# A change to a kernel

A Trainium2 kernel in Tile. Each change is traced through the code before it is run; then its result is given, and at the end why.

## The inputs

From the reference program:

~~~python
D_MODEL = 1024
BATCH = 1
SEQ = 1024
DEPTH = 1
DEC_BATCH = 1
DEC_SEQ = 64
PAST_LEN = 1024
CHUNK = 64
N_PREV_CHUNKS = 8
BAND_PAST = N_PREV_CHUNKS * CHUNK
BAND = BAND_PAST + CHUNK
HEAD_DIM = 64
H_A = 8
H_B = 8
WIDTH_A = H_A * HEAD_DIM
WIDTH_B = H_B * HEAD_DIM
MIX_WIDTH = WIDTH_A + WIDTH_B
IN_COLS = 3 * WIDTH_A + 3 * WIDTH_B + H_B
REL_CLIP = 128
Q_BLOCK = 128
N_MEM = 256
H_M = 4
HEAD_DIM_M = D_MODEL // H_M
D_FF = 2816
CONV_W = 3
EPS = 1e-6
kernel_name = "hybrid_chunk_band_fox_stream_step"
_drawn_inputs = setup_inputs
def setup_inputs(seed: int = 0) -> dict:
    key = jax.random.key(seed)
    ks = jax.random.split(key, 32)
    f32 = jnp.float32
    L = DEPTH
    la = min(BAND_PAST, PAST_LEN)
    def nrm(k, shape, scale=1.0):
        return jax.random.normal(k, shape, f32) * scale
    def gain(k, shape):
        return 1.0 + 0.1 * nrm(k, shape)
    return {
        'x_prompt': nrm(ks[0], (BATCH, SEQ, D_MODEL)),
        'x_sample': nrm(ks[1], (DEC_BATCH, DEC_SEQ, D_MODEL)),
        'cache_a_k': nrm(ks[2], (L, DEC_BATCH, la, H_A, HEAD_DIM)),
        'cache_a_v': nrm(ks[3], (L, DEC_BATCH, la, H_A, HEAD_DIM)),
        'cache_b_k': nrm(ks[4], (L, DEC_BATCH, PAST_LEN, H_B, HEAD_DIM)),
        'cache_b_v': nrm(ks[5], (L, DEC_BATCH, PAST_LEN, H_B, HEAD_DIM)),
        'cache_b_logf': jax.nn.log_sigmoid(3.0 + nrm(ks[6], (L, DEC_BATCH, PAST_LEN, H_B))),
        'cache_mem_k': nrm(ks[7], (L, DEC_BATCH, N_MEM, H_M, HEAD_DIM_M)),
        'cache_mem_v': nrm(ks[8], (L, DEC_BATCH, N_MEM, H_M, HEAD_DIM_M)),
        'state_conv': nrm(ks[9], (L, DEC_BATCH, CONV_W - 1, D_FF)),
        'mem_prompt': nrm(ks[10], (BATCH, N_MEM, D_MODEL)),
        'w_in': nrm(ks[11], (L, D_MODEL, IN_COLS), D_MODEL ** -0.5),
        'b_f': 3.0 + 0.1 * nrm(ks[12], (L, H_B)),
        'g_qa': gain(ks[13], (L, HEAD_DIM)),
        'g_ka': gain(ks[14], (L, HEAD_DIM)),
        'rel_bias': nrm(ks[15], (L, H_A, 2 * REL_CLIP + 1), 0.1),
        'g_qb': gain(ks[16], (L, HEAD_DIM)),
        'g_kb': gain(ks[17], (L, HEAD_DIM)),
        'w_o': nrm(ks[18], (L, MIX_WIDTH, D_MODEL), MIX_WIDTH ** -0.5),
        'g_norm1': gain(ks[19], (L, D_MODEL)),
        'g_norm2': gain(ks[20], (L, D_MODEL)),
        'g_mem': gain(ks[21], (L, D_MODEL)),
        'w_mq': nrm(ks[22], (L, D_MODEL, D_MODEL), D_MODEL ** -0.5),
        'w_mkv': nrm(ks[23], (L, D_MODEL, 2 * D_MODEL), D_MODEL ** -0.5),
        'g_mq': gain(ks[24], (L, HEAD_DIM_M)),
        'g_mk': gain(ks[25], (L, HEAD_DIM_M)),
        'w_mo': nrm(ks[26], (L, D_MODEL, D_MODEL), D_MODEL ** -0.5),
        'g_norm3': gain(ks[27], (L, D_MODEL)),
        'w_up': nrm(ks[28], (L, D_MODEL, 2 * D_FF), D_MODEL ** -0.5),
        'w_conv': nrm(ks[29], (L, CONV_W, D_FF), CONV_W ** -0.5),
        'b_conv': nrm(ks[30], (L, D_FF), 0.02),
        'w_down': nrm(ks[31], (L, D_FF, D_MODEL), D_FF ** -0.5),
    }
def setup_inputs(seed=0):
    import zlib
    import numpy as np
    out = dict(_drawn_inputs(seed))
    spreads = {}
    factors = {'cache_b_logf': 2.864,
     'g_qa': 7.228,
     'rel_bias': 8.0,
     'g_norm2': 4.99,
     'g_mq': 4.36,
     'b_conv': 5.477}
    for name, (base, spread) in spreads.items():
        noise = np.random.default_rng([zlib.crc32(name.encode()), seed]).standard_normal(out[name].shape)
        drawn = base * np.exp(spread * noise) if base else spread * noise
        out[name] = __import__('jax').numpy.asarray(drawn.astype(out[name].dtype))
    for name, factor in factors.items():
        out[name] = (out[name] * factor).astype(out[name].dtype)
    return out
~~~

## The kernel

This version passes the check below. Parts that the changes do not touch are left out, as marked.

~~~python
from contextlib import ExitStack
import concourse.bass as bass
import concourse.tile as tile
from concourse import mybir
from concourse._compat import with_exitstack
F32 = mybir.dt.float32
F32R = mybir.dt.float32r
ACT = mybir.ActivationFunctionType
ALU = mybir.AluOpType
AX = mybir.AxisListType
PSUM = bass.MemoryType.PSUM
DRAM = bass.MemoryType.DRAM
P = 128
T = 1024
S = 64
N = T + S
D = 1024
KT = 8
NT = T // P
NF = 22
PAIRS = (0, 1, 2, 3, 4, 5, 6, 7)
SAMPLES = (4, 7, 5, 6, 0, 1, 3, 2)
SLOW = 7
LEFT = (0, 0, 0, 15)
PER = (4, 8, 9, 12, 6, 5, 6, 0, 0)
STAGE, MIXES = 4, 8
EPS = 1e-6
NEG = -1e30
# ... lines 29 to 34 stand in the diff
    act, dve, pool, pe = nc.scalar, nc.vector, nc.gpsimd, nc.tensor
    def f32(ap):
        return ap.bitcast(F32)
    act.preload_act_table_set("natural_log_exp_and_others")
    const = ctx.enter_context(tc.tile_pool(name="const", bufs=1, side="left"))
    dram = ctx.enter_context(tc.tile_pool(name="dram", bufs=1, space=DRAM))
    ident = const.tile([P, P], F32, name="ident")
    pool.memset(ident, 0.0)
    pool.affine_select(out=ident, in_=ident, compare_op=ALU.not_equal, fill=1.0, base=0,
                       pattern=[[-1, P]], channel_multiplier=1)
    gcol = const.tile([P, 4, KT], F32, name="gcol")
# ... lines 46 to 51 left out
    mixd = dram.tile([8, P, T], F32, name="mixd")
    sqk = dram.tile([8, S, 512], F32, name="sqk")
    sv = dram.tile([8, S, P], F32, name="sv")
    rows = dram.tile([8, P, 769], F32, name="rows")
    negc = dram.tile([8, T], F32, name="negc")
    negs = dram.tile([8, N], F32, name="negs")
    def rsq(pl, ms, out, n, rows=P):
        y = pl.tile([rows, n], F32, name="rsq_y", bufs=3)
        a = pl.tile([rows, n], F32, name="rsq_a", bufs=3)
        act.activation(y, ms, ACT.Ln)
        act.activation(y, y, ACT.Exp, scale=-0.5)
        dve.tensor_tensor(a, ms, y, op=ALU.mult)
        dve.scalar_tensor_tensor(a, a, -0.5, y, op0=ALU.mult, op1=ALU.mult)
        dve.scalar_tensor_tensor(out, a, 1.5, y, op0=ALU.add, op1=ALU.mult)
    small = ctx.enter_context(tc.tile_pool(name="small", bufs=1, side="left"))
    rstd1 = small.tile([P, 9], F32, name="rstd1")
    eps1 = small.tile([P, 9], F32, name="eps1")
    ssq = small.tile([P, 9], F32, name="ssq")
    flog = small.tile([P, 9, 8], F32, name="flog")
    ctok = small.tile([P, NT, 8], F32, name="ctok")
    stok = small.tile([P, 4], F32, name="stok")
    msum, rmem, emem = (small.tile([P, 2], F32, name=x) for x in ("msum", "rmem", "emem"))
# ... lines 74 to 80 stand in the diff
    def bank(tag):
        return ps.tile([P, 512], F32, name=tag, bufs=1 if tag in ("tq", "O") else 2)
    left = ExitStack()
    xp = left.enter_context(tc.tile_pool(name="xp", bufs=1, side="left"))
    wp = left.enter_context(tc.tile_pool(name="wp", bufs=1, side="left"))
    x2 = [xp.tile([P, KT, T], F32R, name=f"x{n}") for n in ("hi", "lo")]
    xs = xp.tile([P, KT, 2, S], F32R, name="xs")
    def load_w(p, k):
        nw = 392 if p == 0 else 384
        raw = wp.tile([P, 392], F32, name="wraw", bufs=4)
        nc.sync.dma_start(raw[:, :nw], i["w0"][k] if p == 0 else i["w1"][p - 1, k])
        return raw
    def split_w(p, k, raw):
        nw = 392 if p == 0 else 384
        hi = wp.tile([P, 392], F32R, name="whi", bufs=12)
        lo = wp.tile([P, 392], F32R, name="wlo", bufs=12)
        act.copy(hi[:, :nw], raw[:, :nw])
        e = dve if k % 2 and (p == 0 or k > 3) else pool
        e.tensor_tensor(lo[:, :nw], raw[:, :nw], f32(hi[:, :nw]), op=ALU.subtract)
        return hi, lo
    def split_x(hi, lo, raw, k):
        if k % 2:
            pool.tensor_scalar(hi, raw, gcol[:, 0, k:k + 1], 1.0, op0=ALU.mult, op1=ALU.mult)
        else:
            act.activation(hi, raw, ACT.Copy, scale=gcol[:, 0, k:k + 1])
        dve.scalar_tensor_tensor(lo, raw, gcol[:, 0, k:k + 1], f32(hi), op0=ALU.mult, op1=ALU.subtract)
    def mem_stats():
        for t in range(2):
            xn = wk.tile([P, N], F32, name="s", bufs=4)
# ... lines 110 to 119 left out
    def stats_end(t0, t1):
        ms = wk.tile([P, 9], F32, name="ms1", bufs=2)
# ... lines 122 to 128 left out
            raw = f32(wk.tile([P, 4, 2, P], F32R, name=("pth", "ptl")[z], bufs=2)).rearrange("p k a t -> p k (a t)")
# ... lines 130 to 133 left out
    def split_col(c, k, raw):
        dst = [xs[:, k, a] for a in range(2)] if c == 4 else [a[:, k, c * 256:(c + 1) * 256] for a in x2]
        split_x(*dst, raw[:, k % 4], k)
    def columns(c, z, raw=None):
        raw = raw or load_x(c, z)
# ... lines 139 to 148 left out
        raw = wa.tile([P, T], F32, name="bias", bufs=2)[:, :784].rearrange("p (k c) -> p k c", k=2)
# ... lines 150 to 166 left out
    class Group:
        def __init__(self):
            self.kh = wa.tile([P, 2, 256], F32R, name="kh", bufs=5)
            self.kl = wa.tile([P, 2, 256], F32R, name="kl", bufs=5)
            self.v = wa.tile([P, 2, 2, 2, 64], F32R, name="v", bufs=5)
            self.q = wa.tile([P, 2, 256], F32R, name="q", bufs=2)
    groups = {}
    def squares(src, rows):
        sq = wk.tile([P, 256], F32, name="sq", bufs=2)
# ... lines 176 to 193 left out
    def gained(hi, lo, src, g, rows=slice(0, P)):
        act.activation(hi, src, ACT.Copy, scale=g)
        dve.scalar_tensor_tensor(lo, src[rows], g[rows], f32(hi[rows]), op0=ALU.mult, op1=ALU.subtract)
    def pieces(n, size, one):
# ... lines 198 to 207 left out
    def place(main, subs):
        for n, f in enumerate(main):
            f()
            for at, g in subs:
                if at == n:
                    g()
    def proj(p, t, subs):
# ... lines 215 to 218 left out
        pj = bank("pj")
# ... lines 220 to 223 left out
        raw = wa.tile([P, 256], F32, name="qkraw", bufs=2)
        act.copy(raw, pj[:, 0:256])
        sq = squares(pj[:, 0:256], P)
# ... lines 227 to 236 left out
        def turn():
            tq = bank("tq").rearrange("p (a b) -> p a b", a=4)
# ... lines 239 to 253 left out
    def proj_sample(p, subs):
        nw = 392 if p == 0 else 384
        pj = bank("pj")
# ... lines 257 to 262 left out
        sq = squares(sm[:, 0:256], S)
# ... lines 264 to 299 left out
        for c0 in range(0, 9, 4):
# ... lines 301 to 308 left out
        for n, dst in ((T, negc), (N, negs)):
# ... lines 310 to 346 left out
        def __init__(self, p, g, h):
            self.p, self.g, self.h = p, g, h
            self.lo = max(0, 2 * g - 4) if p < 4 else 0
# ... lines 350 to 388 left out
        def values(self):
            (a0, a1), (b0, b1) = self.window(0), self.window(1)
            blocks = list(range(a0, b1 + 1))
            self.full = [b for b in blocks if b0 <= b <= a1]
            self.last = blocks[-1]
            self.pts = {}
            r = []
            chunks = [blocks[c:c + 4] for c in range(0, len(blocks), 4)]
            for n, ch in enumerate(chunks):
                r += [lambda ch=ch: self.turn(ch, 0), lambda ch=ch: self.turn(ch, 1)]
                if n:
                    r.append(lambda ch=chunks[n - 1]: self.sum(ch))
            return r + [lambda ch=chunks[-1]: self.sum(ch)]
        def turn(self, ch, j):
            if ch[0] not in self.pts:
                hi = wk.tile([P, 4, 2, P], F32R, name="pth", bufs=2)
                lo = wk.tile([P, 4, 2, P], F32R, name="ptl", bufs=2)
# ... lines 406 to 442 left out
    todo, late, turns, ends, extra, held = [], [], [], [], [], []
    def substeps(slow=False):
        sc = todo[0].scores() if todo else []
# ... lines 446 to 449 left out
        first = held[:]
# ... lines 451 to 495 left out
    left = ExitStack()
    mp = left.enter_context(tc.tile_pool(name="mp", bufs=1, side="left"))
    kmd = dram.tile([4, 2, P, 256], F32, name="kmd")
    vmd = dram.tile([2, P, T], F32, name="vmd")
    mem = [mp.tile([P, KT, 256], F32R, name=f"m{n}") for n in ("hi", "lo")]
# ... lines 501 to 503 left out
        raw = wk.tile([P, N], F32, name="s", bufs=4)[:, :1024].rearrange("p (k t) -> p k t", k=4)
# ... lines 505 to 508 left out
        raw = mp.tile([P, 4, 256], F32, name="mwraw", bufs=2)
# ... lines 510 to 512 left out
        raw = wraw[n, y // 2][:, 2 * (y % 2):2 * (y % 2) + 2]
        hi = mp.tile([P, 2, 256], F32R, name="mwhi", bufs=6)
        lo = mp.tile([P, 2, 256], F32R, name="mwlo", bufs=6)
# ... lines 516 to 528 left out
    def mem_end(n, t):
        pj = mpj.pop((n, t))[:, :256]
        kv = mp.tile([P, 256], F32, name="kv", bufs=2)
        kvs[n, t] = kv
        rows_ = slice(t * P, (t + 1) * P)
        cols = slice((n % 4) * 256, (n % 4 + 1) * 256)
        if n < 4:
            ms = mp.tile([P, 1], F32, name="mms", bufs=2)
            r = mp.tile([P, 1], F32, name="mr", bufs=2)
            sq = wk.tile([P, 256], F32, name="sq", bufs=2)
# ... lines 539 to 547 left out
    def mem_turn(n, t):
        kv = kvs.pop((n, t))
        if n < 4:
            tq = bank("PT").rearrange("p (a b) -> p a b", a=4)
# ... lines 552 to 556 left out
    class Sample:
        def __init__(self, p):
            self.p = p
            self.ctx = 512 if p < 4 else T
            self.nc = self.ctx // 512
            self.ck, self.cv = (i["cak"], i["cav"]) if p < 4 else (i["cbk"], i["cbv"])
        def load(self):
            p, n = self.p, self.ctx + S
            self.qd = mq.tile([S, 4, P], F32, name="sqd", bufs=2)
            nc.sync.dma_start(self.qd.rearrange("t h d -> t (h d)"), sqk[p])
            self.vraw = mq.tile([S, 2, 64], F32, name="svn", bufs=2)
            nc.sync.dma_start(self.vraw.rearrange("t h d -> t (h d)"), sv[p])
            b = self.s = wk.tile([P, N], F32, name="s", bufs=4)
            for h in range(2):
                r = slice(h * S, h * S + S)
                if p < 4:
                    nc.sync.dma_start(b[r, :n], toeplitz(2 * p + h, S, n))
                else:
                    nc.sync.dma_start(b[r, :n], negs[2 * (p - 4) + h:2 * (p - 4) + h + 1].broadcast_to([S, n]))
            self.kraw, self.craw, self.kc, self.vc = [], [], {}, []
            for h in range(2):
                raw = mq.tile([P, T], F32, name="kraw", bufs=3)[:, :self.ctx]
                nc.sync.dma_start(raw, self.ck[2 * (p % 4) + h])
                self.kraw.append(raw)
            for c in range(self.nc):
                raw = mq.tile([P, 4, 2, 64], F32, name="vraw", bufs=3)
                nc.sync.dma_start(raw.rearrange("p k h d -> p (k h d)"), self.cv[p % 4, c])
                self.craw.append(raw)
        def prep(self):
# ... lines 586 to 589 left out
            tq = bank("tq").rearrange("p (a b) -> p a b", a=4)
# ... lines 591 to 603 left out
        def splitk(self, h):
            k = self.kraw.pop(0)
            for c in range(self.nc):
                raw = k[:, c * 512:(c + 1) * 512]
                hi = mq.tile([P, 512], F32R, name="kchi", bufs=4)
                lo = mq.tile([P, 512], F32R, name="kclo", bufs=4)
# ... lines 610 to 644 left out
        def turn(self, c):
# ... lines 646 to 648 left out
            rows_, n = (S, 1) if last else (P, 4)
            pt = bank("PT").rearrange("p (a b) -> p a b", a=4)
            hi = wk.tile([P, 4, 2, P], F32R, name="pth", bufs=2)[:, :, c % 2]
            lo = wk.tile([P, 4, 2, P], F32R, name="ptl", bufs=2)[:, :, c % 2]
# ... lines 653 to 657 left out
        def sum(self, c):
            last = c == self.nc
            if c == 0:
                self.op = ps.tile([P, 2, P], F32, name="O", bufs=1).rearrange("p a b -> p (a b)")
            rows_, n = (S, 1) if last else (P, 4)
# ... lines 663 to 668 left out
                t = wk.tile([P, 64], F32, name="st", bufs=2)
# ... lines 670 to 674 left out
        def out(self):
            tq = bank("PT").rearrange("p (a b) -> p a b", a=4)
# ... lines 677 to 681 left out
    for u, (n, t) in enumerate(units):
        for c in range(4):
# ... lines 684 to 697 left out
            line.append(piece)
    line.append(lambda: mem_turn(*units[-1]))
    def step(n, subs):
        weave(line[:n], subs)
        del line[:n]
# ... lines 703 to 709 left out
        step(n, substeps())
    assert not (todo or late or turns or ends)
    heads.close()
    rest = ExitStack()
    mq = rest.enter_context(tc.tile_pool(name="mq", bufs=1, side="right"))
    smix = mq.tile([P, 8, S], F32, name="smix")
    samples = [Sample(p) for p in SAMPLES]
    samples[0].load()
# ... lines 718 to 725 stand in the diff
        def fetch(self):
            while len(self.raws) < 3 and self.n + len(self.raws) < len(srcs):
                raw = self.pl.tile([P, 4, P], F32, name="raw", bufs=3)
                nc.sync.dma_start(raw, srcs[self.n + len(self.raws)])
                self.raws.append(raw)
        def upto(self, n):
            while self.n < min(n, len(srcs)):
                raw = self.raws.pop(0)
                hi = self.pl.tile([P, 4, P], F32R, name="hi", bufs=4)
                lo = self.pl.tile([P, 4, P], F32R, name="lo", bufs=4)
                act.copy(hi, raw)
                pool.tensor_tensor(lo, raw, f32(hi), op=ALU.subtract)
                self.tiles[self.n] = hi, lo
                self.n += 1
                self.fetch()
        def done(self, j):
            self.tiles.pop(j)
            self.upto(j + 5)
    def gemm(out, j, x, c, end):
        c0, cn = CHUNKS[c]
        def piece(k):
            w = stream.tiles[j + k // 4]
            for n, (a, b) in enumerate(SPLIT):
                pe.matmul(out()[:, :cn], w[a][:, k % 4], x[b][k][:, c0:c0 + cn], start=k == 0 and n == 0, stop=k == KT - 1 and n == 2)
            if end and k % 4 == 3:
                stream.done(j + k // 4)
        return [lambda k=k: piece(k) for k in range(KT)]
    class Product:
        def __init__(self, j, x, c, end, tag="pj"):
            self.tag, self.t = tag, None
            self.pieces = gemm(self.out, j, x, c, end)
        def out(self):
            if self.t is None:
                self.t = bank(self.tag)
            return self.t
    mixr = []
    first = [Product(2 * m, mixr, c, c == 2) for m, c in ((0, 0), (0, 1))]
    def parts(pl, name):
        return [[pl.tile([P, N + 4], F32R, name=f"{name}{x}{k}")[:, :N] for k in range(KT)] for x in range(2)]
    def open_left():
        nonlocal stream
        left.close()
        ha = late_left.enter_context(tc.tile_pool(name="ha", bufs=1, side="left"))
        stream = Stream(late_left.enter_context(tc.tile_pool(name="wr", bufs=1, side="left")))
# ... lines 770 to 787 left out
        return ha, [lambda k=k: split_load(k) for k in range(KT)], x
    old, mixes_todo, ha = [], [], None
    todo = first[:]
    for x in range(len(samples) + 1):
        if not line and ha is None:
            ha, mixes_todo, early_x = open_left()
        cur = samples[x] if x < len(samples) else None
        nxt = samples[x + 1] if x + 1 < len(samples) else None
# ... lines 796 to 804 left out
        del line[:PER[x]]
        if ha and not mixes_todo:
            stream.upto(4)
            if todo:
                main = todo.pop(0).pieces
        subs += mixes_todo[:MIXES]
        del mixes_todo[:MIXES]
# ... lines 812 to 817 left out
    for k in range(KT):
        act.copy(mixr[0][k][:, T:N], smix[:, k])
        dve.tensor_tensor(mixr[1][k][:, T:N], smix[:, k], f32(mixr[0][k][:, T:N]), op=ALU.subtract)
    rest.close()
    right.close()
    x1d = dram.tile([8, P, N], F32, name="x1d")
    xd = dram.tile([8, P, N], F32, name="x2d")
    hb = ctx.enter_context(tc.tile_pool(name="hb", bufs=1, side="right"))
    pl = ctx.enter_context(tc.tile_pool(name="pl", bufs=1, side="right"))
    ones = hb.tile([P, P], F32, name="ones")
    dve.memset(ones, 1.0)
    def wide():
        return [[t[:, k] for k in range(KT)] for t in (hb.tile([P, KT, N], F32R, name=x) for x in ("hhi", "hlo"))]
    BUFS = {"qhi": 2, "qlo": 2, "kvraw": 2, "s": 3}
# ... lines 832 to 847 stand in the diff
            if firsts and n == 0:
                xr = early_x
            else:
                nc.sync.dma_start(xr, res[m, :, c0:c0 + cn])
# ... lines 852 to 858 stand in the diff
            nc.sync.dma_start(out[m, :, c0:c0 + cn], xo)
            hi, lo = (nxt[z][m][:, c0:c0 + cn] for z in range(2))
            act.activation(hi, xo, ACT.Copy, scale=gcol[:, gi, m:m + 1])
            dve.scalar_tensor_tensor(lo, xo, gcol[:, gi, m:m + 1], f32(hi), op0=ALU.mult, op1=ALU.subtract)
            if m == 0:
                act.activation(acc[c][:, :cn], xo, ACT.Square, scale=1.0 / 32)
            else:
# ... lines 866 to 873 stand in the diff
    h2 = wide()
    def after_o(c, acc):
        c0, cn = CHUNKS[c]
        st = bank("PT").rearrange("p (t z) -> p t z", z=2)
        for t in range(3):
# ... lines 879 to 885 stand in the diff
    nc.sync.dma_start(gq, i["g_mq"])
    dve.tensor_scalar(gq, gq, 1.0 / 16, None, op0=ALU.mult)
    oT = parts(ha, "a")
    kv, kvraw = {}, {}
    def kv_src(h, what):
        if what[0] == "k":
            return (kmd if what[1] == "P" else i["cmk"])[h].rearrange("d p t -> p d t")
        return (vmd if what[1] == "P" else i["cmv"])[:, :, h * 256:(h + 1) * 256].rearrange("b p d -> p b d")
    def load_kv(h, what):
        kvraw[h, what] = f32(tmp("kvraw", [P, 2, 256]))
        nc.sync.dma_start(kvraw[h, what], kv_src(h, what))
    def split_kv(h, what):
        raw = kvraw.pop((h, what))
        kv[h, what] = [tmp(what + x, [P, 2, 256]) for x in "hl"]
        act.copy(kv[h, what][0], raw)
        pool.tensor_tensor(kv[h, what][1], raw, f32(kv[h, what][0]), op=ALU.subtract)
    class Mem:
        def __init__(self, h, c):
            self.h, self.c = h, c
            self.c0, self.cn = CHUNKS[c]
            self.rows = [min(P, self.cn - t * P) for t in range(3)]
            self.parts = [(0, 384, "P")] if c < 2 else [(0, 256, "P"), (256, 320, "S")]
        def query(self):
            self.q = [tmp(x, [P, 2, 384]) for x in ("qhi", "qlo")]
            self.sq = f32(tmp("sq", [P, 2, 384]))
            h, cn = self.h, self.cn
            r = []
            for d in range(2):
                g = Product(16 + 4 * h + 2 * d, h2, self.c, self.c == 2)
                def end(d=d, g=g):
# ... lines 916 to 924 left out
        def norm(self):
            st = bank("PT").rearrange("p (t z) -> p t z", z=2)
            ms = pl.tile([P, 3], F32, name="ms", bufs=2)
# ... lines 928 to 973 left out
        def value(self, d):
# ... lines 975 to 982 left out
            dst = [oT[z][2 * self.h + d][:, self.c0:self.c0 + self.cn] for z in range(2)]
# ... lines 984 to 999 left out
    for n, u in enumerate(mems):
        h, c = u.h, u.c
        a, b = (mems[n - 1] if n else None), (mems[n - 2] if n > 1 else None)
        subs = attending(a, b) + take()
        def move(h, what):
            split_kv(h, what)
            x = kinds.index((h, what)) + 2
            if x < len(kinds):
                load_kv(*kinds[x])
        if c == 0:
            subs.append((8, lambda: move(h, "kP")))
        elif c == 1:
            subs += [(5, lambda: move(h, "vP")), (14, lambda: move(h, "kS"))]
        else:
# ... lines 1014 to 1023 stand in the diff
        dve.tensor_scalar(ms, st, EPS, None, op0=ALU.add)
        act.activation(y, ms, ACT.Ln)
# ... lines 1026 to 1087 stand in the diff
            for j in range(1, 3):
# ... lines 1089 to 1132 stand in the diff
def in_order(tc):
    last = {}
    for ins in list(tc.nc.cur_bb.bb.instructions):
        engine = str(ins.engine).split(".")[-1]
        if ins.outs and engine in last:
            out = getattr(ins.outs[0], "bass_ap", None)
            if out is not None and f"{engine} {out.tensor.name.rpartition('_')[0]}" in ORDERED:
                tc.add_manual_dep(ins, last[engine], mybir.DependencyInfo(
                    mybir.DependencyClass.NoSync, mybir.DependencyReason.DATA), reason="order")
        last[engine] = ins.name
_OUTS = {
    "yT": (8, 128, 1088), "ak": (576, 512), "av": (576, 512), "bk": (1088, 512), "bv": (1088, 512),
    "logf": (1088, 8), "mk": (256, 1024), "mv": (256, 1024), "conv": (128, 22, 4),
}
def _pack(x):
# ... lines 1148 to 1150 left out
    r = {"xn": xn, "xT": xn.T.reshape(8, 128, 1088)}
    w = a["w_in"][0].reshape(8, 128, 3080)
    parts = []
    for p in range(8):
        base = 0 if p < 4 else 1536
        c = (p % 4) * 128
        parts.append(np.concatenate([w[:, :, base + s * 512 + c:base + s * 512 + c + 128] for s in range(3)], -1))
    r["w0"] = np.concatenate([parts[0], w[:, :, 3072:]], -1)
    r["w1"] = np.stack(parts[1:])
    r["gcol"] = np.stack([a[g][0].reshape(8, 128).T for g in ("g_norm1", "g_norm2", "g_norm3", "g_mem")])
# ... lines 1161 to 1183 left out
def _unpack(r):
    import numpy as np
    y = r["yT"].reshape(1024, 1088).T
    cv = r["conv"].transpose(1, 0, 2).reshape(2816, 4).T
# ... lines 1188 to 1211 left out
    for name, shape in _OUTS.items():
# ... lines 1213 to 1217 left out
~~~

## The check

Each version is built for the chip and then run in the instruction-level simulator with its race detector on. The run must end, and the outputs must be finite and agree with the reference within bounds. A version can fail by a data race, a semaphore race, a deadlock, NaN or inf, wrong values, a read of memory that it has not written, or a refusal by the build. The simulator fills memory that was never written with NaN and refuses most reads of bytes that still belong to an earlier tile. Tile gives a tile its slot at its first write; tiles of one tag take their slots in the order in which the code first writes them, while other ready work may be reordered; a deadlock over slots is found when the kernel is built. The race detector takes semaphore waits and drains, with what follows from them, as order. Queue order serves between TensorE's matmuls and transposes, except in the row-tile case below; on another engine it does not order a compute instruction's write after an earlier compute instruction's read, whatever the distance. It also counts as data races, when nothing orders them, two engines on one PSUM bank and 32-partition quadrant, reads included; two matmuls from different row tiles of one tiling mode into one bank and quadrant; and two Pool instructions in which different Q7 cores both read or both write the same 16 partitions, the cores being counted from each operand's start partition. A wait on an engine's compute instruction covers its earlier compute instructions. Most reads of SBUF or PSUM bytes last written under another tensor's name are refused, padding included.

## Change 1, to the kernel above

~~~diff
--- before.py
+++ after.py
@@ -29,6 +29,8 @@
 BIG = 3e38
 SPLIT = ((0, 0), (0, 1), (1, 0))
 CHUNKS = ((0, 384), (384, 384), (768, 320))
+H, Q = N // 2, N // 4
+ROWS = (0, 4, 1, 5, 2, 6, 3, 7)
 @with_exitstack
 def hybrid_step(ctx: ExitStack, tc: tile.TileContext, i: dict, o: dict):
     nc = tc.nc
@@ -74,7 +76,8 @@
     dve.memset(flog, 0.0)
     dve.memset(ssq, 1.0)
     right = ExitStack()
-    ps = ctx.enter_context(tc.tile_pool(name="ps", bufs=1, space=PSUM))
+    banks = ExitStack()
+    ps = banks.enter_context(tc.tile_pool(name="ps", bufs=1, space=PSUM))
     wk = right.enter_context(tc.tile_pool(name="wk", bufs=1, side="right"))
     heads = ExitStack()
     wa = heads.enter_context(tc.tile_pool(name="wa", bufs=1, side="right"))
@@ -718,8 +721,7 @@
     step(0, [samples[0].prep, lambda: samples[0].splitk(0)])
     late_left = ExitStack()
     stream = None
-    srcs = [i[n][m][:, 4 * c:4 * c + 4] for n, nm in (("w_o", 8), ("w_mq", 8), ("w_mo", 8)) for m in range(nm) for c in range(2)]
-    srcs += [i["w_up"][m][:, 4 * c:4 * c + 4] for f in range(NF) for m in (f, NF + f) for c in range(2)]
+    srcs = [i[n][m][:, 4 * c:4 * c + 4] for n, ms in (("w_o", range(8)), ("w_mq", range(8)), ("w_mo", ROWS)) for m in ms for c in range(2)]
     class Stream:
         def __init__(self, pl):
             self.pl, self.raws, self.tiles, self.n = pl, [], {}, 0
@@ -832,16 +834,17 @@
     def tmp(tag, shape):
         return pl.tile(shape, F32R, name=tag, bufs=BUFS.get(tag, 1))
     def row(tag, n=384):
-        shape = [P, 2, 384] if tag in ("qhi", "qlo") else [P, 2, 256]
+        shape = [P, 2, 384] if tag in ("qhi", "qlo", "sq", "pth", "ptl") else [P, 2, 256]
         return f32(tmp(tag, shape)).rearrange("p a b -> p (a b)")[:, :n]
     deferred = []
     def take():
         r = deferred[:]
         deferred.clear()
         return r
-    def project(j, x, order, firsts, res, out, nxt, gi, accs, after):
-        acc = [row(tag) for tag in accs]
-        for n, (m, c) in enumerate(order):
+    def project(j, x, order, rows_of, firsts, res, out, nxt, gi, accs, after, after_row):
+        acc = accs
+        for n, (w, c) in enumerate(order):
+            m = rows_of[w]
             c0, cn = CHUNKS[c]
             xr = row("qhi", 768)
             xr, xo = xr[:, 0:cn], xr[:, 384:384 + cn]
@@ -852,7 +855,7 @@
             if n < len(firsts):
                 g = firsts[n]
             else:
-                g = Product(j + 2 * m, x, c, c == 2, "PT" if firsts and n < 4 else "pj")
+                g = Product(j + 2 * w, x, c, c == 2, "PT" if firsts and n < 4 else "pj")
             yield g
             g = g.t[:, :cn]
             dve.tensor_tensor(xo, g, xr, op=ALU.add)
@@ -866,8 +869,10 @@
                 sq = row("qlo", cn)
                 act.activation(sq, xo, ACT.Square, scale=1.0 / 32)
                 pool.tensor_tensor(acc[c][:, :cn], acc[c][:, :cn], sq, op=ALU.add)
-            if m == KT - 1:
+            if w == KT - 1:
                 deferred.append((4, lambda c=c: after(c, acc[c])))
+            if c == 2:
+                after_row(m)
     ORDER = [(0, 0), (0, 1), (1, 0), (0, 2), (1, 1), (1, 2)] + [(m, c) for m in range(2, 8) for c in range(3)]
     e2 = hb.tile([P, 9], F32, name="e2")
     dve.memset(e2, 1.0)
@@ -879,7 +884,7 @@
             rows = min(P, cn - t * P)
             pe.matmul(st[:rows, t], acc[:, t * P:t * P + rows], ones[:, 0:2], start=True, stop=True)
             dve.tensor_scalar(e2[:rows, 3 * c + t:3 * c + t + 1], st[:rows, t, 0:1], EPS, EPS, op0=ALU.add, op1=ALU.mult)
-    for n, g in enumerate(project(0, mixr, ORDER, first, i["xT"], x1d, h2, 1, ("kSh", "kSl", "vSh"), after_o)):
+    for n, g in enumerate(project(0, mixr, ORDER, range(8), first, i["xT"], x1d, h2, 1, [row(x) for x in ("kSh", "kSl", "vSh")], after_o, lambda m: None)):
         if n > 1 or g in todo:
             place(g.pieces, take())
     gq = hb.tile([P, 2], F32, name="gq")
@@ -1014,10 +1019,9 @@
             subs.append((8, lambda: move(h, "vS")))
         place(u.query(), subs)
     h3 = wide()
-    norms = {}
-    def after_mo(c, acc):
-        cn = CHUNKS[c][1]
-        st = bank("PT")[:, :cn]
+    rs = []
+    def norm3(c, acc, st):
+        c0, cn = CHUNKS[c]
         pe.matmul(st, ones, acc[:, :cn], start=True, stop=True)
         ms, y, a = row("qlo", 768), row("qlo", 768), None
         ms, y, a = ms[:, 0:cn], ms[:, 384:384 + cn], y[:, 0:cn]
@@ -1026,62 +1030,183 @@
         act.activation(y, y, ACT.Exp, scale=-0.5)
         dve.tensor_tensor(a, ms, y, op=ALU.mult)
         dve.scalar_tensor_tensor(a, a, -0.5, y, op0=ALU.mult, op1=ALU.mult)
-        if c == 0:
-            norms[0] = f32(tmp("pth", [P, 2, 384])).rearrange("p a b -> p (a b)")
-            norms[1] = f32(tmp("ptl", [P, 2, 384])).rearrange("p a b -> p (a b)")
-        dve.scalar_tensor_tensor(rstd(c), a, 1.5, y, op0=ALU.add, op1=ALU.mult)
-    def rstd(c, a=0, b=None):
-        cn = CHUNKS[c][1]
-        return norms[c // 2][:, (c % 2) * 384 + a:(c % 2) * 384 + (cn if b is None else b)]
+        if not rs:
+            rs.extend(row(tag, 768)[:, :H] for tag in ("ptl", "pth"))
+        for z in range(2):
+            t0, t1 = max(c0, z * H), min(c0 + cn, z * H + H)
+            if t0 < t1:
+                dve.scalar_tensor_tensor(rs[z][:, t0 - z * H:t1 - z * H], a[:, t0 - c0:t1 - c0], 1.5, y[:, t0 - c0:t1 - c0],
+                                         op0=ALU.add, op1=ALU.mult)
+    last_norm = []
+    def after_mo(c, acc):
+        if c < 2:
+            norm3(c, acc, bank("PT")[:, :CHUNKS[c][1]])
+        else:
+            last_norm.append(acc)
+    def sum_of_halves(j):
+        (hi, lo), t = [z[j] for z in h3], row("sq", 768)[:, :H]
+        dve.tensor_tensor(t, f32(hi[:, :H]), f32(lo[:, :H]), op=ALU.add)
+        dve.tensor_tensor(t, f32(hi[:, H:]), t, op=ALU.subtract)
+        dve.tensor_tensor(t, f32(lo[:, H:]), t, op=ALU.add)
+        act.copy(hi[:, H:], t)
+        pool.tensor_tensor(lo[:, H:], t, f32(hi[:, H:]), op=ALU.subtract)
+    NAMES = ("X1", "Z1", "X2", "Z2", "Y1", "Y2", "Y3")
+    OPENS = {"X1": "X2", "Z1": "Z2", "Y1": "Y3"}
+    def parts_of(hi, lo, src, e):
+        act.copy(hi, src)
+        e.tensor_tensor(lo, src, f32(hi), op=ALU.subtract)
+        return hi, lo
+    class Side:
+        def __init__(self, places, srcs):
+            self.places, self.srcs = places, srcs
+        def load(self):
+            self.q = [p() for p in self.places]
+            for t, s in zip(self.q, self.srcs):
+                nc.sync.dma_start(t, s)
+    class Left(Side):
+        def source(self, what, e):
+            a11, a12, a21, a22 = self.q
+            if what == "Z1":
+                e.tensor_tensor(a21, a21, a22, op=ALU.add)
+            if what == "Z2":
+                e.tensor_tensor(a21, a21, a11, op=ALU.subtract)
+                e.tensor_tensor(a12, a12, a21, op=ALU.subtract)
+            if what == "Y2":
+                e.tensor_tensor(a11, a22, a21, op=ALU.subtract)
+            return {"X1": a11, "Z1": a21, "X2": a12, "Z2": a12, "Y1": a21, "Y2": a11, "Y3": a22}[what]
+    class Right(Side):
+        def source(self, what, e):
+            b11, b12, b21, b22 = self.q
+            if what == "Z1":
+                e.tensor_tensor(b12, b12, b11, op=ALU.subtract)
+            if what == "Y1":
+                e.tensor_tensor(b22, b22, b12, op=ALU.subtract)
+            if what == "Y2":
+                e.tensor_tensor(b11, b22, b11, op=ALU.subtract)
+            if what == "Y3":
+                e.tensor_tensor(b21, b21, b22, op=ALU.subtract)
+            return {"X1": b11, "Z1": b12, "X2": b21, "Z2": b22, "Y1": b22, "Y2": b11, "Y3": b21}[what]
+    lefts = [0]
+    def left_place():
+        n = lefts[0] % 7
+        lefts[0] += 1
+        if n < 4:
+            return [stream.pl.tile([P, 4, P], F32R, name=x, bufs=4).rearrange("p k c -> p (k c)") for x in ("hi", "lo")]
+        return [tmp(x, [P, 2, 256]).rearrange("p a b -> p (a b)") for x in (("vPh", "vPl"), ("kPh", "kPl"), ("kvraw", "kvraw"))[n - 4]]
+    def weight_raw(n):
+        if n % 2 == 0:
+            r = [lambda: stream.pl.tile([P, 4, P], F32, name="raw", bufs=3).rearrange("p k c -> p (k c)")] * 3
+            return r + [lambda: row("kSh", 512)]
+        return [lambda x=x: row(x, 512) for x in ("kSl", "vSh", "vSl", "sq")]
+    ups = []
+    for n in range(NF):
+        f = n // 2 + n % 2 * NF
+        quarters = [i["w_up"][m][:, 4 * c:4 * c + 4].rearrange("p k c -> p (k c)") for m in (f, f + NF // 2) for c in range(2)]
+        ups.append(Left(weight_raw(n), quarters))
+    order = [(0, x) for x in NAMES[:4]]
+    for n in range(NF):
+        nxt = [(n + 1, x) for x in NAMES[:4]] if n + 1 < NF else []
+        order += [(n, "Y1")] + nxt[:1] + [(n, "Y2")] + nxt[1:2] + [(n, "Y3")] + nxt[2:]
+    ops = {}
+    def prepare(g):
+        if g >= len(order):
+            return
+        n, what = order[g]
+        if n == 0 and what == "X1":
+            ups[0].load()
+            ups[1].load()
+        e = dve if what in ("Z1", "Y1", "Y3") else pool
+        ops[n, what] = parts_of(*left_place(), ups[n].source(what, dve), e)
+        if what == "Y3" and n + 2 < NF:
+            ups[n + 2].load()
+    AHEAD = 4
     last = attending(mems[-1], mems[-2])
-    for n, g in enumerate(project(32, oT, ORDER, [], x1d, xd, h3, 2, ("kPh", "kPl", "kSh"), after_mo)):
+    for n, g in enumerate(project(32, oT, ORDER, ROWS, [], x1d, xd, h3, 2, [row("kPh"), row("kPl"), early_x], after_mo,
+                                  lambda m: m > 3 and sum_of_halves(m - 4))):
         subs = [(at - 8 * n, f) for at, f in last if 0 <= at - 8 * n < 8] + take()
         if n == 2:
             subs += [(0, lambda: mems[-1].value(0)), (1, lambda: mems[-1].value(1))]
         place(g.pieces, subs)
-    rows_ = [ha.tile([P, N + 4], F32R, name=f"a{x}{k}") for x in range(2) for k in range(KT)]
-    y = [f32(r) for r in rows_[:8]]
-    acts = [[rows_[8 + 2 * b + z][:, :N] for z in range(2)] for b in range(2)]
-    gps = [f32(rows_[12 + b]) for b in range(2)]
-    ts = [f32(rows_[14 + b]) for b in range(2)]
-    cw = pl.tile([P, 2, 384], F32R, name="sq")
-    cw = f32(cw).rearrange("p a b -> p (a b)")
-    cw, cv, sc = (cw[:, a * NF:b * NF].rearrange("p (f j) -> p f j", f=NF) for a, b in ((0, 4), (4, 8), (8, 10)))
+    for _, f in take():
+        f()
+    for g in range(AHEAD):
+        prepare(g)
+    banks.close()
+    ps = ctx.enter_context(tc.tile_pool(name="ps2", bufs=1, space=PSUM, reuse_waits="tile"))
+    def wide_bank():
+        return ps.tile([P, 2, 512], F32, name="W", bufs=4)
+    def both(w):
+        return w[:, :, :Q]
+    def halves(ap):
+        return ap.rearrange("p (z q) -> p z q", z=2)
+    def arow(n):
+        return ha.tile([P, N + 4], F32R, name=f"a{n // 8}{n % 8}")
+    trows = [[arow(4 * x + j) for j in range(4)] for x in range(3)]
+    def right(what, part, j):
+        if what in ("X1", "X2", "Z1", "Z2"):
+            k, c = {"X1": (j, 0), "X2": (j + 4, 0), "Z1": (j, H), "Z2": (j + 4, H)}[what]
+            return h3[part][k][:, c:c + H]
+        return trows[("Y1", "Y2", "Y3").index(what)][j][:, part * H:part * H + H]
+    xbanks = {}
+    def product(n, what, left, rights, c0=0, begin=True, end=True):
+        fresh = what in OPENS
+        if fresh and begin:
+            xbanks[n, what[0]] = wide_bank()
+        w = xbanks[n, what[0]]
+        k = len(rights)
+        final = what in OPENS.values()
+        for z in range(2):
+            for j in range(k):
+                for x, (a, b) in enumerate(SPLIT):
+                    pe.matmul(w[:, z, :Q], left(a, j), rights[j][b][:, z * Q:z * Q + Q],
+                              start=fresh and begin and j == 0 and x == 0, stop=final and end and j == k - 1 and x == 2, skip_group_check=True)
+        return w
+    scratch = [r[:, z * H:z * H + H] for r in (f32(arow(14)), f32(arow(15))) for z in range(2)]
+    def t2(j):
+        e = pool if j == 3 else dve
+        t, (h1, l1), (h2_, l2) = scratch[j], [z[j][:, H:] for z in h3], [z[j + 4][:, H:] for z in h3]
+        e.tensor_tensor(t, f32(h1), f32(l1), op=ALU.add)
+        e.tensor_tensor(t, f32(h2_), t, op=ALU.subtract)
+        e.tensor_tensor(t, f32(l2), t, op=ALU.add)
+        parts_of(right("Y1", 0, j), right("Y1", 1, j), t, e)
+    def t34(what, j):
+        t = scratch[j]
+        if what == "Y2":
+            u = row(("qhi", "qlo")[j % 2], 768)[:, :H]
+            hi, lo = [z[j][:, :H] for z in h3]
+            dve.tensor_tensor(u, t, f32(hi), op=ALU.subtract)
+            dve.tensor_tensor(u, u, f32(lo), op=ALU.subtract)
+        else:
+            u = t
+            hi, lo = [z[j + 4][:, :H] for z in h3]
+            dve.tensor_tensor(u, f32(hi), t, op=ALU.subtract)
+            dve.tensor_tensor(u, u, f32(lo), op=ALU.add)
+        parts_of(right(what, 0, j), right(what, 1, j), u, pool)
+    gps = [f32(arow(12 + z)) for z in range(2)]
+    cst = f32(tmp("s", [P, 256]))
+    cw, cv, sc = (cst[:, a * NF:b * NF].rearrange("p (f j) -> p f j", f=NF) for a, b in ((0, 4), (4, 8), (8, 10)))
     nc.sync.dma_start(cw, i["conv"])
     nc.sync.dma_start(sc, i["state"])
-    def segments(c):
-        c0, cn = CHUNKS[c]
-        return [(c0, c0 + cn, 2)] if c < 2 else [(c0, T, 2), (T, N, 4)]
-    class Tile:
+    ad = dram.tile([NF, P, N], F32, name="ad")
+    LATER = ((0, T - H, 0), (T - H, H, 2))
+    class Gate:
         def __init__(self, f):
-            self.f = f
-            self.a = acts[f % 2]
-            self.todo = [(m, c) for m in range(8) for c in range(3)]
-            self.raw = []
-        def load_down(self):
-            for z in range(2):
-                raw = f32(tmp("kvraw", [P, 2, 256])).rearrange("p a b -> p (a b)")
-                nc.sync.dma_start(raw, i["w_down"][self.f, :, z * 512:(z + 1) * 512])
-                self.raw.append(raw)
-        def split_down(self):
-            b = self.f % 2
-            tags = (("kPh", "kPl", "vPh", "vPl"), ("kSh", "kSl", "vSh", "vSl"))[b]
-            self.wd = [[tmp(tags[2 * x + z], [P, 2, 256]).rearrange("p a b -> p (a b)") for z in range(2)] for x in range(2)]
-            for z in range(2):
-                act.copy(self.wd[0][z], self.raw[z])
-                pool.tensor_tensor(self.wd[1][z], self.raw[z], f32(self.wd[0][z]), op=ALU.subtract)
-        def run(self, prev):
-            f = self.f
-            gp, t = gps[f % 2], ts[f % 2]
-            self.load_down()
-            pool.memset(gp[:, 0:2], 0.0)
-            pool.tensor_copy(gp[:, T + 2:T + 4], sc[:, f])
-            for c in range(3):
-                g = Product(48 + 4 * f, h3, c, c == 2)
-                place(g.pieces, [(3, lambda: prev and prev.down(2)), (7, lambda: prev and prev.down(2))] + take())
-                c0 = CHUNKS[c][0]
-                for a, b, sh in segments(c):
-                    dve.tensor_tensor(gp[:, a + sh:b + sh], g.t[:, a - c0:b - c0], rstd(c, a - c0, b - c0), op=ALU.mult)
+            self.f = (f, f + NF // 2)
+            self.t = None
+        def begin(self):
+            for z, f in enumerate(self.f):
+                pool.memset(gps[z][:, 0:2], 0.0)
+                pool.tensor_copy(gps[z][:, T + 2:T + 4], sc[:, f])
+        def first(self, z, src, e):
+            e.tensor_tensor(out_of(gps[z][:, 2:2 + H], src), src, rs_of(0, src), op=ALU.mult)
+        def later(self, z, src):
+            for a, b, s in LATER:
+                pool.tensor_tensor(gps[z][:, 2 + H + a + s:2 + H + b + s], src[:, a:b], rs[1][:, a:b], op=ALU.mult)
+        def conv(self, z):
+            f, gp = self.f[z], gps[z]
+            if z == 0:
+                self.t = [f32(arow(14 + z)) for z in range(2)]
+            t = self.t[z]
             pool.tensor_copy(cv[:, f, 0:2], gp[:, T:T + 2])
             pool.tensor_copy(cv[:, f, 2:4], gp[:, N + 2:N + 4])
             act.activation(t[:, 0:N + 2], gp[:, 0:N + 2], ACT.Identity, scale=cw[:, f, 0:1], bias=cw[:, f, 3:4])
@@ -1089,44 +1214,135 @@
                 dve.scalar_tensor_tensor(t[:, 0:N + 2], gp[:, j:N + 2 + j], cw[:, f, j:j + 1], t[:, 0:N + 2],
                                          op0=ALU.mult, op1=ALU.add)
             act.activation(t[:, 0:N + 2], t[:, 0:N + 2], ACT.Silu)
-            for c in range(3):
-                c0 = CHUNKS[c][0]
-                for a, b, sh in segments(c):
-                    pool.tensor_tensor(t[:, a + sh - 2:b + sh - 2], t[:, a + sh - 2:b + sh - 2], rstd(c, a - c0, b - c0), op=ALU.mult)
-            for c in range(3):
-                c0, cn = CHUNKS[c]
-                g = Product(48 + 4 * f + 2, h3, c, c == 2)
-                place(g.pieces, [(3, lambda: prev and prev.down(2)), (7, lambda: prev and prev.down(2))] + take())
-                r = row("qhi", cn)
-                for a, b, sh in segments(c):
-                    dve.tensor_tensor(r[:, a - c0:b - c0], g.t[:, a - c0:b - c0], t[:, a + sh - 2:b + sh - 2], op=ALU.mult)
-                act.copy(self.a[0][:, c0:c0 + cn], r)
-                pool.tensor_tensor(self.a[1][:, c0:c0 + cn], r, f32(self.a[0][:, c0:c0 + cn]), op=ALU.subtract)
-            self.split_down()
-        def down(self, n):
-            f = self.f
-            for m, c in self.todo[:n]:
-                c0, cn = CHUNKS[c]
-                d = bank(("PT", "O", "PT", "tq")[(m * 3 + c) % 4])
-                for z, (x, w) in enumerate(SPLIT):
-                    pe.matmul(d[:, :cn], self.wd[x][m // 4][:, (m % 4) * P:(m % 4 + 1) * P], self.a[w][:, c0:c0 + cn], start=z == 0, stop=z == 2)
-                dst = y[m][:, c0:c0 + cn]
-                if f == 0:
-                    xr = row("qlo", cn)
-                    nc.sync.dma_start(xr, xd[m, :, c0:c0 + cn])
-                    dve.tensor_tensor(dst, d[:, :cn], xr, op=ALU.add)
+            pool.tensor_tensor(t[:, 0:H], t[:, 0:H], rs[0], op=ALU.mult)
+            for a, b, s in LATER:
+                pool.tensor_tensor(t[:, H + a + s:H + b + s], t[:, H + a + s:H + b + s], rs[1][:, a:b], op=ALU.mult)
+    def out_of(ap, src):
+        return halves(ap) if len(src.shape) == 3 else ap
+    def rs_of(z, src):
+        return halves(rs[z]) if len(src.shape) == 3 else rs[z]
+    class Value:
+        def __init__(self, gate):
+            self.f, self.gate = gate.f, gate
+        def begin(self):
+            pass
+        def first(self, z, src, e):
+            t = self.gate.t[z]
+            e.tensor_tensor(out_of(t[:, 0:H], src), src, out_of(t[:, 0:H], src), op=ALU.mult)
+            nc.sync.dma_start(ad[self.f[z], :, 0:H], t[:, 0:H])
+        def later(self, z, src):
+            t = self.gate.t[z]
+            for a, b, s in LATER:
+                pool.tensor_tensor(t[:, H + a + s:H + b + s], src[:, a:b], t[:, H + a + s:H + b + s], op=ALU.mult)
+                nc.sync.dma_start(ad[self.f[z], :, H + a:H + b], t[:, H + a + s:H + b + s])
+        def conv(self, z):
+            pass
+    users = []
+    for n in range(NF):
+        users.append(Gate(n // 2) if n % 2 == 0 else Value(users[-1]))
+    sums = {}
+    def finish(n, what, w):
+        u, w = users[n], both(w)
+        if what == "X1":
+            u.begin()
+            sums[n] = [row("qhi", 768)[:, :H], None, None]
+            act.copy(halves(sums[n][0]), w)
+        x1, z1, z2 = sums[n]
+        if what == "Z1":
+            z1 = sums[n][1] = row("qlo", 768)[:, :H]
+            dve.tensor_tensor(halves(z1), w, halves(x1), op=ALU.add)
+        if what == "X2":
+            u.first(0, w, dve)
+        if what == "Z2":
+            z2 = sums[n][2] = row("qlo", 768)[:, :H]
+            dve.tensor_tensor(halves(z2), w, halves(x1), op=ALU.add)
+        if what == "Y1":
+            dve.tensor_tensor(halves(z2), w, halves(z2), op=ALU.add)
+            u.later(0, z2)
+            u.conv(0)
+        if what == "Y2":
+            dve.tensor_tensor(halves(z1), w, halves(z1), op=ALU.add)
+            u.later(1, z1)
+        if what == "Y3":
+            dve.tensor_tensor(halves(x1), w, halves(x1), op=ALU.add)
+            u.first(1, x1, pool)
+            u.conv(1)
+    for g, (n, what) in enumerate(order):
+        hi_lo = ops.pop((n, what))
+        w = product(n, what, lambda a, j: hi_lo[a][:, j * P:(j + 1) * P], [[right(what, b, j) for b in range(2)] for j in range(4)])
+        prepare(g + AHEAD)
+        if g == 0:
+            norm3(2, last_norm[0], wide_bank()[:, 0, :CHUNKS[2][1]])
+            for j in range(4):
+                t2(j)
+        finish(n, what, w)
+        if g in (2, 3):
+            for j in range(4):
+                t34({2: "Y2", 3: "Y3"}[g], j)
+    nc.sync.dma_start(o["conv"], cv)
+    DOWN = ("X1", "X2", "Z1", "Z2", "Y1", "Y2", "Y3")
+    groups_ = [range(a, min(a + 2, NF // 2)) for a in range(0, NF // 2, 2)]
+    steps = [(g, what) for g in range(len(groups_)) for what in DOWN]
+    big = [f32(hb.tile([P, KT, N], F32R, name=x)).rearrange("p k t -> p (k t)") for x in ("hhi", "hlo")]
+    y = [f32(arow(n)) for n in (4, 5, 6, 7, 8, 9, 14, 15)]
+    x1s = [r[:, z * H:z * H + H] for r in (f32(arow(10)), f32(arow(11))) for z in range(2)]
+    for m in range(8):
+        nc.sync.dma_start(y[m][:, :N], xd[m])
+    downs = {}
+    def load_down(f):
+        at = f % 4
+        acts = [lambda x=x: big[0][:, (4 * at + x) * H:(4 * at + x) * H + H] for x in range(4)]
+        ws = [lambda x=x: big[1][:, (4 * at + x) * 512:(4 * at + x) * 512 + 512] for x in range(4)]
+        f2 = f + NF // 2
+        wq = [i["w_down"][f, :, 0:512], i["w_down"][f2, :, 0:512], i["w_down"][f, :, 512:], i["w_down"][f2, :, 512:]]
+        downs[f] = Left(ws, wq), Right(acts, [ad[f, :, 0:H], ad[f, :, H:], ad[f2, :, 0:H], ad[f2, :, H:]])
+        for s in downs[f]:
+            s.load()
+    rights_ = [0]
+    def right_place():
+        n = rights_[0] % 6
+        rights_[0] += 1
+        t = arow((12, 13, 0, 1, 2, 3)[n])
+        return t[:, 0:H], t[:, H:2 * H]
+    down_ops = {}
+    def prepare_down(s, f, side):
+        g, what = steps[s]
+        if what == "X1" and side == 0:
+            load_down(f)
+        e = pool if side or what in ("X2", "Z2", "Y2") else dve
+        place = left_place if side == 0 else right_place
+        down_ops[s, f, side] = parts_of(*place(), downs[f][side].source(what, dve), e)
+    def jobs(s):
+        if s >= len(steps):
+            return []
+        return [lambda f=f, side=side: prepare_down(s, f, side) for f in groups_[steps[s][0]] for side in range(2)]
+    for f in jobs(0):
+        f()
+    for s, (g, what) in enumerate(steps):
+        todo = jobs(s + 1)
+        fs = groups_[g]
+        for m in range(4):
+            w = product(m, what, lambda a, j: down_ops[s, fs[j], 0][a][:, m * P:(m + 1) * P], [down_ops[s, f, 1] for f in fs])
+            for f in todo[:1]:
+                f()
+            del todo[:1]
+            w = both(w)
+            if what == "X1":
+                if g == 0:
+                    act.copy(halves(x1s[m]), w)
                 else:
-                    dve.tensor_tensor(dst, d[:, :cn], dst, op=ALU.add)
-                if f == NF - 1:
-                    nc.sync.dma_start(o["yT"][m, :, c0:c0 + cn], dst)
-            del self.todo[:n]
-    prev = None
-    for f in range(NF):
-        u = Tile(f)
-        u.run(prev)
-        prev = u
-    prev.down(24)
-    nc.sync.dma_start(o["conv"], cv)
+                    dve.tensor_tensor(halves(x1s[m]), w, halves(x1s[m]), op=ALU.add)
+                if g == len(groups_) - 1:
+                    for dst in (y[m][:, H:N], y[m + 4][:, 0:H], y[m + 4][:, H:N]):
+                        pool.tensor_tensor(dst, dst, x1s[m], op=ALU.add)
+                continue
+            k, c = {"X2": (m, 0), "Z1": (m + 4, H), "Z2": (m, H), "Y1": (m, H), "Y2": (m + 4, H), "Y3": (m + 4, 0)}[what]
+            dst = y[k][:, c:c + H]
+            dve.tensor_tensor(halves(dst), w, halves(dst), op=ALU.add)
+            if g == len(groups_) - 1 and what not in ("Z1", "Z2"):
+                nc.sync.dma_start(o["yT"][k, :, c:c + H], dst)
+        for f in todo:
+            f()
     late_left.close()
     in_order(tc)
 ORDERED = {"Activation xhi", "Pool xhi", "DVE xlo", "Activation whi", "DVE wlo", "Pool wlo", "SP wraw", "DVE v"}
~~~

### Trace

1. Hunks in diff order.
 - Module: new `H`=544, `Q`=272, `ROWS`.
 - PSUM pool `ps` moves into its own stack `banks`.
 - `srcs` loses w_up, and w_mo follows `ROWS`.
 - `row` gives "sq", "pth", "ptl" 768 columns.
 - `project` takes `rows_of`, `after_row`, ready-made accumulators; `early_x` replaces "kSh" in the second call.
 - `norm3` writes `rs` (tags ptl/pth); `sum_of_halves` rewrites h3[0..3][:, H:].
 - `Left`/`Right`/`prepare` build seven-product operands in raw, kS*, vS*, sq, hi/lo, vP*, kP*, kvraw.
 - `ps2` holds tag W, 4 buffers of two banks.
 - Gate/Value/`finish` write gps, t and DRAM `ad`.
 - The down phase re-tiles hhi/hlo and the "a.." rows.

2. Is the algebra right? `Left.source`: Z1 gives S1=a21+a22; Z2 gives S2=S1-a11 and a12-S2; Y2 gives a22-S2=a11-a21. `Right`: T1=b12-b11, T2=b22-T1, T3=T2-b11=b22-b12, and Y3 = b21-T2. With accumulation X1→X2, Z1→Z2, Y1→Y2→Y3: C11=X2; C12=x1+Z2+Y1; C22=x1+Z1+Y2; C21=x1+Y3. `finish` does exactly `z2`+=Y1 into later(0), `z1`+=Y2 into later(1), `x1`+=Y3 into first(1). The signs agree with the seven-product scheme.

3. Are the quantities mutated too early? Order for trip 0 is X1,Z1,X2,Z2,Y1,X1(1),Y2,Z1(1),Y3,X2(1),Z2(1). a12 is split for X2 before Z2 overwrites it; a11 is split for X1 and read by Z2 before Y2 replaces it. In the down order X1,X2,Z1,Z2,Y1,Y2,Y3 the same holds, and b21 is changed only at Y3. Closed.

4. The up phase's right operands: `sum_of_halves(j)` computes hi2-(hi1+lo1)+lo2 = T1 into columns H:. It runs for m=4..7 with j=m-4. `ROWS` places row 4 at w=1; its c=2 is the sixth entry `(1, 2)`, after (0,2), so row 0 is complete. Row 7 at w=7 follows row 3 at w=6. `t2` forms B22-T1; `t34` "Y2" subtracts hi and lo of B11; "Y3" is hi-t+lo. Y1 is needed at g=4, while t2 ran at g=0 and t34 at g=2,3. Good.

5. Weight indices: `Product(j + 2 * w` meets `srcs` entries ordered by ROWS, while residual, gain and output use m. `m == 0` is w=0, so the accumulator's Square write comes first. For the up phase n=0 gives tiles 0 and 11; n=1 gives 22 and 33; n=21 gives 32 and 43. Gate and value pair correctly.

6. PSUM flags and banks: W is [P,2,512] F32, 4 KiB; four make 16 KiB, all eight banks, after `banks.close()`. Each z is its own bank. `start` falls on j=0, x=0 of X1, Z1 or Y1 in each bank, so no group clears another's bits; the Trainium skill's PSUM page says `first_mm` clears the whole 2 KiB bank, and here one group owns each bank. Mid-group reads are allowed by that page when synchronised, and Tile tracks both accesses to the tile, so X2 waits for the X1 copy.

7. Could W slots deadlock? First writes go X1(0), norm, Z1(0), Y1(0), X1(1). The fifth needs a freed slot, such as X1(0)'s, whose last read is X2's `first`, before it in code. Steady state holds Y(n), X(n+1), Z(n+1): three. Down: X of m=0..3 takes four; Z1 of m=0 waits for X2's read of m=0, already issued. No cycle.

8. SBUF rings. Left operands rotate over seven places; `prepare(g + AHEAD)` leaves at most five live, with hi/lo at 4 buffers. For the raw weights, `ups[n+2].load()` sits after Y3(n)'s split, the last read of that parity. "kSh" is taken by ups[0] before `norm3(2)` reads its accumulator; would that stick? The third accumulator is now `early_x`, so "kSh" is not held. "kPh"/"kPl" serve accumulators 0 and 1, whose `norm3` calls come before `prepare`. Where `early_x` is made is left out; its existing use as `xr` needs 384 columns, and the new use needs 320.

9. qhi/qlo have two buffers each. z1(0) is in qlo when `t34` at g=2 asks for one qlo and one qhi beside x1(0); each temporary ends before the next of its tag, and z2 comes at g=3 after Y2's temporaries. Z1(n+1) follows Y2(n), after z1(n) and z2(n) are spent. X1(n+2) follows Y3(n). Closed.

10. Gate rows: gps covers 0:2 memset, 2:546 first, 546:1026 later, 1026:1028 state, 1028:1092 later: every byte up to N+4 is written before conv reads it. conv(0) is called at Y1 and conv(1) at Y3, when that half's first and later are both issued: z=0 X2 then Y1, z=1 Y2 then Y3. t sample columns start at 1026, matching `H + a + s`. rs spans: chunk 0 fills rs[0] 0:384, chunk 1 fills rs[0] 384:544 and rs[1] 0:224, chunk 2 fills rs[1] 224:544, before finish(0,X1). No hole.

11. t reuse: Value(1) finishes with t[1] at Y3(1); Gate(2) conv(0) follows at Y1(2). The scratch in a16/a17 ends at g=3, and conv begins at g=4. A slot is given at first write after the earlier readers.

12. Engine legality: Pool operands, among them `z1`, `z2`, `x1`, t and rs, are all SBUF; PSUM `w` goes only to `act.copy` and `dve`, one PSUM input each. "s" holds 220 of 256 columns. big has 16×544=8704 = KT·N columns and 16×512=8192 for weights.

13. Down: at=f%4 alternates groups; f=8,9 reuse 0,1 after group 0..1 is done. `ad` is a DRAM tile, so loads follow its stores. Right ring of six holds four. For last group [10], k=1, start and stop still fall on x=0 and x=2. x1s is added to (m,H), (m+4,0), (m+4,H) in X1; C11 needs none, as X2 includes X1. Outputs leave after X2, Y1, Y2, Y3, each quadrant once.

14. Names: `right` becomes a function after `right.close()`; `place` is rebound only locally in `prepare_down`. `reuse_waits="tile"` is a builder option whose effect no printed line shows.

15. Weighing: no fault was met. The riskiest new access is the raw/kSh load before the last norm, closed by `early_x` as third accumulator; next are the PSUM pool handover and the unseen size of `early_x`. The forecast is that the version passes.

Verdict before the run: it passes the check (chance of passing: 80 in 100).

### Result

The version passed the check. It also gave the right result on a Trainium2 chip.

## Why change 1 passed

A near version deadlocked:

~~~text
DeadlockException: Deadlock detected!
Tile a12_20122 (needed by I-20197, InstTensorCopy from kernel.py::1332) is waiting for a slot of tag 'a12' (without tag= or offset=, a tile's tag is its name) of pool 'ha' (bufs=1); all of that tag's slots are held by a12_20121.
Tile a13_20124 (needed by I-20232, InstTensorCopy from kernel.py::1332) is waiting for a slot of tag 'a13' (without tag= or offset=, a tile's tag is its name) of pool 'ha' (bufs=1); all of that tag's slots are held by a13_20123.
[cut]
~~~

From that version to this one:

~~~diff
--- before.py
+++ after.py
@@ -1162,5 +1162,5 @@
                               start=fresh and begin and j == 0 and x == 0, stop=final and end and j == k - 1 and x == 2, skip_group_check=True)
         return w
-    scratch = [f32(arow(14 + z // 2))[:, (z % 2) * H:(z % 2) * H + H] for z in range(4)]
+    scratch = [r[:, z * H:z * H + H] for r in (f32(arow(14)), f32(arow(15))) for z in range(2)]
     def t2(j):
         e = pool if j == 3 else dve
@@ -1277,7 +1277,7 @@
                 t2(j)
         finish(n, what, w)
-        if g in (2, 4):
+        if g in (2, 3):
             for j in range(4):
-                t34({2: "Y2", 4: "Y3"}[g], j)
+                t34({2: "Y2", 3: "Y3"}[g], j)
     nc.sync.dma_start(o["conv"], cv)
     DOWN = ("X1", "X2", "Z1", "Z2", "Y1", "Y2", "Y3")
@@ -1286,5 +1286,5 @@
     big = [f32(hb.tile([P, KT, N], F32R, name=x)).rearrange("p k t -> p (k t)") for x in ("hhi", "hlo")]
     y = [f32(arow(n)) for n in (4, 5, 6, 7, 8, 9, 14, 15)]
-    x1s = [f32(arow(10 + m // 2))[:, (m % 2) * H:(m % 2) * H + H] for m in range(4)]
+    x1s = [r[:, z * H:z * H + H] for r in (f32(arow(10)), f32(arow(11))) for z in range(2)]
     for m in range(8):
         nc.sync.dma_start(y[m][:, :N], xd[m])
~~~

The riskiest place is the down phase's running X1 sum. `x1s = [r[:, z * H:z * H + H] for r in (f32(arow(10)), f32(arow(11))) for z in range(2)]` calls `arow` once per row, so `x1s[0]` and `x1s[1]` are halves of one tile "a12", and `x1s[2]` and `x1s[3]` halves of one "a13".

The near version called `f32(arow(10 + m // 2))` for every m, which makes two tiles of each name in pool 'ha' (bufs=1). Its message says this: a12_20122 waits for the slot that a12_20121 holds, and a13_20124 for that of a13_20123. The waiting InstTensorCopy is, likely, `act.copy(halves(x1s[m]), w)` for m = 1 and m = 3.

The holder `x1s[0]` is added to in every later group. Those adds need W slots; W tiles are first written in code order, and m = 1's W is not freed until its X1 copy has run. The X2 matmuls of m = 1 add into that same W, so they also wait for the copy and keep their operand places, which later steps need. So, by inference from the code, the first tile's last use waits, through W and these places, for the second's first write.

The rule is the message's: with one buffer, a second tile of a tag needs the first released. The build refused the near version, so nothing of it reached a chip. This version passed the check and was right on the chip.

The trace in hindsight. The forecast was right, but the place where a near version broke was not examined. Step 13 came nearest: it traced the x1s additions without counting how many tiles of "a12" and "a13" are made. Steps 7, 9 and 11 did close the W, qhi/qlo and a16/a17 slots.

One inexact detail, step 13: "f=8,9 reuse 0,1 after group 0..1 is done". With `at = f % 4`, f=4,5 (group 2) reuse 0,1 first; f=8,9 (group 4) reuse them after group 2.

Steps 8 and 14 left open the size of `early_x` and the effect of `reuse_waits="tile"`, both unprinted; the pass and the right chip result settle both for this kernel.

To carry over. When a change cuts several views out of named single-buffer tiles, count the allocation calls per name: if a later tile's first write must come before the earlier tile's last use, the build deadlocks.
